# A change to a kernel

A Trainium2 kernel in Tile. Each change is traced through the code before it is run; then its result is given, and at the end why.

## The inputs

From the reference program:

~~~python
D_MODEL = 1024
BATCH = 1
SEQ = 512
DEPTH = 1
N_ATTN_HEADS = 8
HEAD_DIM = 64
ATTN_WIDTH = N_ATTN_HEADS * HEAD_DIM
N_CONV_GROUPS = 8
CONV_GROUP_DIM = 64
CONV_WIDTH = N_CONV_GROUPS * CONV_GROUP_DIM
CONV_KSIZE = 3
D_FF = 2816
Q_BLOCK = 128
N_SUBLAYERS = 3
N_MOD = 3
EPS = 1e-6
FFN_RES_WEIGHT = 0.5
MIX_IN_WIDTH = 3 * CONV_WIDTH + 3 * ATTN_WIDTH + 2 * D_MODEL
CHUNK = 64
PLE_DIM = 256
GMLP_GROUPS = 8
GMLP_GROUP_DIM = 128
GMLP_WIDTH = GMLP_GROUPS * GMLP_GROUP_DIM
GMLP_BLOCK = 128
FOX_HEADS = 16
FOX_HEAD_DIM = 64
FOX_WIDTH = FOX_HEADS * FOX_HEAD_DIM
CONV_WIDTH_2 = 3
N_BRANCH = 2
IN_COLS = 2 * GMLP_WIDTH + 3 * FOX_WIDTH + FOX_HEADS + N_BRANCH * D_MODEL
_drawn_inputs = setup_inputs
def setup_inputs(seed=0):
    out = dict(first_inputs(seed))
    for name, value in second_inputs(seed + 1).items():
        if name != "x":
            out[name + "_2"] = value
    return out
def setup_inputs(seed=0):
    import zlib
    import numpy as np
    out = dict(_drawn_inputs(seed))
    spreads = {}
    factors = {'norm1_g': 8.0,
     'norm2_g': 6.278,
     'b_merge': 8.0,
     'norm3_g': 45.82,
     'norm_mix_g_2': 4.313,
     'gmlp_ln_g_2': 8.0,
     'gmlp_ln_b_2': 8.0,
     'norm_ffn_g_2': 12.215,
     'conv_b_2': 12.459,
     'norm_ple_g_2': 200.0,
     'norm_final_g_2': 22.534,
     'gmlp_b_s_2': 3.014,
     'p_2': 8.0,
     'w_ple_2': 8.0,
     'w_ple_gate_2': 8.0}
    for name, (base, spread) in spreads.items():
        noise = np.random.default_rng([zlib.crc32(name.encode()), seed]).standard_normal(out[name].shape)
        drawn = base * np.exp(spread * noise) if base else spread * noise
        out[name] = __import__('jax').numpy.asarray(drawn.astype(out[name].dtype))
    for name, factor in factors.items():
        out[name] = (out[name] * factor).astype(out[name].dtype)
    return out
~~~

## The kernel

This version passes the check below. Parts that the changes do not touch are left out, as marked.

~~~python
from contextlib import ExitStack, nullcontext
import concourse.bass as bass
import concourse.tile as tile
from concourse import mybir
from concourse.masks import make_identity
from concourse._compat import with_exitstack
F32 = mybir.dt.float32
F32R = mybir.dt.float32r
AF = mybir.ActivationFunctionType
ALU = mybir.AluOpType
P = 128
D = 1024
S = 512
KT = D // P
NB = S // P
FF = 2816
NF = FF // P
EPS = 1e-6
NEG = -1e30
@with_exitstack
def kernel_body(
    ctx: ExitStack, tc: tile.TileContext,
# ... lines 23 to 27 left out
):
    nc = tc.nc
    PSUM = bass.MemoryType.PSUM
    const = ctx.enter_context(tc.tile_pool(name="const", bufs=1))
    wp = ctx.enter_context(tc.tile_pool(name="wp", bufs=2))
    hp = ctx.enter_context(tc.tile_pool(name="hp", bufs=1))
    up = ctx.enter_context(tc.tile_pool(name="up", bufs=KT))
    sp = ctx.enter_context(tc.tile_pool(name="sp", bufs=2))
    ps = ctx.enter_context(tc.tile_pool(name="ps", bufs=4, space=PSUM))
    dr = ctx.enter_context(tc.tile_pool(name="dr", bufs=1, space=bass.MemoryType.DRAM))
    def mm_bank(shape=(P, S)):
        return ps.tile(list(shape), F32, tag="mm", name="mm_ps", bufs=3)
    def z_bank(shape=(P, S)):
        return ps.tile(list(shape), F32, tag="z", name="z_ps")
    def o_bank():
        return ps.tile([P, S], F32, tag="po", name="po_ps", bufs=1)
    ident = const.tile([P, P], F32, name="ident")
    make_identity(nc, ident)
    ones_col = const.tile([P, 1], F32, name="ones_col")
    nc.gpsimd.memset(ones_col, 1.0)
    mhalf = const.tile([P, NB], F32, name="mhalf")
    nc.gpsimd.memset(mhalf, -0.5)
    cols_a = const.tile([P, 88], F32, name="cols_a")
    cols_b = const.tile([P, 120], F32, name="cols_b")
    cols_c = const.tile([P, 132], F32, name="cols_c")
    modc = const.tile([P, 72], F32, name="modc")
    gmod_t = const.tile([P, 3, KT], F32, name="gmod")
    gate_t = const.tile([P, 3, KT], F32, name="gate")
    csil = const.tile([P, KT], F32, name="csil")
    gcomb = const.tile([P, KT], F32, name="gcomb")
    sel = const.tile([P, 1], F32, name="sel_col")
# ... lines 59 to 61 left out
    def set_tables(name):
        tc.keep_in_program_order(nc.scalar.preload_act_table_set(name))
    def row(ap, n):
        return ap.rearrange("(r f) -> r f", f=P)[0:n]
    with tc.tile_pool(name="stage", bufs=1) as stage:
        st_a = stage.tile([88, P], F32, name="st_a")
        st_b = stage.tile([120, P], F32, name="st_b")
        st_c = stage.tile([66, 2, P], F32, name="st_c")
        xs = stage.tile([P, NB, D], F32, name="xs")
        junk = stage.tile([P, D], F32, name="junk")
        ssx = stage.tile([P, NB], F32, name="ssx")
# ... lines 73 to 79 left out
        def raw_tile():
            return wp.tile([P, 8 * 256], F32, tag="raw", name="w_raw")
        def load_w(src, kt, n):
            raw = raw_tile()
            v = raw[:, 0:kt * n].rearrange("p (k n) -> p k n", n=n)
            nc.sync.dma_start(out=v, in_=src.rearrange("(k p) n -> p k n", p=P))
            return raw
        def load_pair(src_a, src_b, kt, n):
            raw = raw_tile()
            v = raw[:, 0:kt * 2 * n].rearrange("p (k two n) -> p k two n", two=2, n=n)
            nc.sync.dma_start(out=v[:, :, 0, :], in_=src_a.rearrange("(k p) n -> p k n", p=P))
            nc.sync.dma_start(out=v[:, :, 1, :], in_=src_b.rearrange("(k p) n -> p k n", p=P))
            return raw
        def load_stack(src_a, src_b, n):
            raw = raw_tile()
            v = raw.rearrange("p (k n) -> p k n", n=n)
            kt = src_a.shape[0] // P
            nc.sync.dma_start(out=v[:, 0:kt, :], in_=src_a.rearrange("(k p) n -> p k n", p=P))
            nc.sync.dma_start(out=v[:, kt:2 * kt, :],
                              in_=src_b.rearrange("(k p) n -> p k n", p=P))
            return raw
        def split_w(src, hi=None, lo=None):
            if hi is None:
                shape = [P, src.shape[1], src.shape[2]]
                hi, lo = (
                    wp.tile([P, 8 * P], F32R, tag=tag, name=tag, bufs=4)[
                        :, 0:shape[1] * shape[2]].rearrange("p (k n) -> p k n", n=shape[2])
                    for tag in ("whi", "wlo"))
            nc.scalar.activation(out=hi, in_=src, func=AF.Copy)
            nc.vector.tensor_tensor(out=lo, in0=src, in1=hi.bitcast(F32), op=ALU.subtract)
            return hi, lo
        def by_feature(raw, kt=KT):
            v = raw[:, 0:kt * 256].rearrange("p (k n) -> p k n", n=256)
            return [split_w(v[:, :, r * P:(r + 1) * P]) for r in range(2)]
        def by_row(raw, kt, n):
            v = raw[:, 0:kt * n].rearrange("p (k n) -> p k n", n=n)
            step = 8 * P // n
            out = []
            for k0 in range(0, kt, step):
                hi, lo = split_w(v[:, k0:k0 + step, :])
                out += [(hi[:, k, :], lo[:, k, :]) for k in range(step)]
            return out
        def proj(acc, w, u, k0=0, cols=slice(0, S)):
            whi, wlo = w
            n = len(u)
            for k in range(n):
                uhi, ulo = u[k]
                a = whi[:, k0 + k, :]
                b = wlo[:, k0 + k, :]
                nc.tensor.matmul(acc, lhsT=a, rhs=uhi[:, cols], start=k == 0, stop=False)
                nc.tensor.matmul(acc, lhsT=a, rhs=ulo[:, cols], start=False, stop=False)
                nc.tensor.matmul(acc, lhsT=b, rhs=uhi[:, cols], start=False, stop=k == n - 1)
        def proj_tok(acc, w, u, t0, c0, n):
            kt = len(u)
            for k in range(kt):
                uhi, ulo = u[k]
                a = uhi[:, t0:t0 + P]
                b = ulo[:, t0:t0 + P]
                wh = w[k][0][:, c0:c0 + n]
                wl = w[k][1][:, c0:c0 + n]
                nc.tensor.matmul(acc, lhsT=a, rhs=wh, start=k == 0, stop=False)
                nc.tensor.matmul(acc, lhsT=a, rhs=wl, start=False, stop=False)
                nc.tensor.matmul(acc, lhsT=b, rhs=wh, start=False, stop=k == kt - 1)
        def split_act(src, pool, tag, bufs=None):
            kw = {} if bufs is None else {"bufs": bufs}
            hi = pool.tile([P, S], F32R, tag=tag + "h", name=tag + "_hi", **kw)
            lo = pool.tile([P, S], F32R, tag=tag + "l", name=tag + "_lo", **kw)
            nc.scalar.activation(out=hi, in_=src, func=AF.Copy)
            nc.vector.tensor_tensor(out=lo, in0=src, in1=hi.bitcast(F32), op=ALU.subtract)
            return hi, lo
        ada_acc = [None]
        def ada_chunk(g, pool):
            q = g % 4
            v = pool.tile([P, KT, 256], F32, tag="adaw", name="ada_w")
            nc.sync.dma_start(out=v, in_=w_ada[0][:, 256 * g:256 * (g + 1)].rearrange(
                "(k p) n -> p k n", p=P))
            if q == 0:
                ada_acc[0] = pool.tile([P, 4, 256], F32, tag="ada", name="ada_acc", bufs=1)
# ... lines 158 to 171 left out
            rows = pool.tile([P, 256], F32, tag="arow", name="ada_rows", bufs=1)
# ... lines 173 to 195 left out
        def shift(sub, j):
            f = (sub * 3) * KT + j
            return modc[:, f:f + 1]
        def gmod(sub, j):
            return gmod_t[:, sub, j:j + 1]
        def gate(sub, j):
            return gate_t[:, sub, j:j + 1]
        h = [hp.tile([P, S], F32, name=f"h{j}") for j in range(KT)]
        ALL = slice(0, S)
        HALVES = (slice(0, S // 2), slice(S // 2, S))
        last_pow = [None]
        def inv_of(ss):
            n = ss.shape[1]
            v = sp.tile([P, NB], F32, tag="var", name="var")[:, 0:n]
            nc.vector.tensor_scalar(out=v, in0=ss, scalar1=1.0 / D, scalar2=EPS, op0=ALU.mult,
                                    op1=ALU.add)
            inv = sp.tile([P, NB], F32, tag="inv", name="inv", bufs=4)[:, 0:n]
            last_pow[0] = nc.gpsimd.tensor_tensor(out=inv, in0=v, in1=mhalf[:, 0:n], op=ALU.pow)
            return inv
        def bcast(inv, bank):
            pb = bank()
            for m in range(inv.shape[1]):
                nc.tensor.matmul(pb[:, m * P:(m + 1) * P],
                                 lhsT=inv[:, m:m + 1].to_broadcast([P, P]), rhs=ident,
                                 start=True, stop=True)
            return pb
        class Stat:
            def __init__(self):
                self.acc = sp.tile([P, S], F32, tag="acc", name="acc", bufs=2)
            def add(self, j, cols=ALL, scale=1.0):
                if j == 0:
                    nc.scalar.activation(out=self.acc[:, cols], in_=h[j][:, cols], func=AF.Square,
                                         scale=scale)
                    return
                sq = sp.tile([P, S], F32, tag="wk", name="sq")
                nc.scalar.activation(out=sq[:, cols], in_=h[j][:, cols], func=AF.Square,
                                     scale=scale)
                nc.vector.tensor_add(out=self.acc[:, cols], in0=self.acc[:, cols],
                                     in1=sq[:, cols])
            def total(self, cols=ALL):
                pv = z_bank()
                m0 = cols.start // P
                n = cols.stop // P - m0
                for m in range(n):
                    self.last = nc.tensor.matmul(
                        pv[:, m:m + 1], lhsT=self.acc[:, (m0 + m) * P:(m0 + m + 1) * P],
                        rhs=ones_col, start=True, stop=True)
                return pv[:, 0:n]
        def new_u():
            return [tuple(up.tile([P, S], F32R, tag=tag, name=tag) for tag in ("uh", "ul"))
                    for _ in range(KT)]
        def modulate(sub, u, pb, cols=ALL):
            for j in range(KT):
                hi, lo = (t[:, cols] for t in u[j])
                t = sp.tile([P, S], F32, tag="wk", name="ut")[:, cols]
                nc.vector.scalar_tensor_tensor(out=t, in0=h[j][:, cols], scalar=gmod(sub, j),
                                               in1=pb[:, 0:cols.stop - cols.start],
                                               op0=ALU.mult, op1=ALU.mult)
                nc.scalar.activation(out=hi, in_=t, func=AF.Identity, bias=shift(sub, j))
                nc.vector.scalar_tensor_tensor(out=lo, in0=t, scalar=shift(sub, j),
                                               in1=hi.bitcast(F32), op0=ALU.add,
                                               op1=ALU.subtract)
        def behind(nxt, j, cols):
            if nxt is None or j < KT - 1 or cols.start == 0:
                return nullcontext()
            return tc.issue_after(nxt.st.last.ins)
        class Modulated:
            def __init__(self, sub):
                self.sub = sub
                self.st = Stat()
                self.pieces = []
            def add(self, j, cols):
                self.st.add(j, cols)
                if j == KT - 1:
                    pb = bcast(inv_of(self.st.total(cols)), z_bank if self.pieces else o_bank)
                    self.pieces.append((pb, cols))
            def operand(self):
                u = new_u()
                for pb, cols in self.pieces:
                    modulate(self.sub, u, pb, cols)
                return u
        def down_tiles(src, kt, by_halves=True):
            pieces = {}
            steps = [(j, ALL) for j in range(KT)]
            if by_halves:
                steps = steps[:6] + [(j, cols) for cols in HALVES for j in range(6, KT)]
            for j, cols in steps:
                q = j // 2
                if q not in pieces:
                    pieces[q] = by_feature(load_w(src[:, 256 * q:256 * (q + 1)], kt, 256), kt)
                yield j, cols, pieces[q][j % 2]
        def scaled(j, g, u=None, cols=ALL):
            if u is None:
                u = tuple(up.tile([P, S], F32R, tag=tag, name=tag) for tag in ("uh", "ul"))
            hi, lo = (t[:, cols] for t in u)
            nc.scalar.activation(out=hi, in_=h[j][:, cols], func=AF.Copy, scale=g[:, j:j + 1])
            nc.vector.scalar_tensor_tensor(out=lo, in0=h[j][:, cols], scalar=g[:, j:j + 1],
                                           in1=hi.bitcast(F32), op0=ALU.mult, op1=ALU.subtract)
            return u
        ple_d = dr.tile([P, NB, D], F32, name="ple_d")
        pin = stage.tile([P, NB, 256], F32, name="pin")
        nc.sync.dma_start(out=pin, in_=p_2[0, 0].rearrange("(m p) e -> p m e", p=P))
        pT = []
# ... lines 299 to 305 left out
        ple = stage.tile([P, NB, D], F32, name="ple")
        def embed(m):
            for hf in range(2):
                pe = mm_bank()
                proj_tok(pe, w, pT, m * P, hf * S, S)
                nc.scalar.activation(out=ple[:, m, hf * S:(hf + 1) * S], in_=pe, func=AF.Copy)
# ... lines 312 to 333 left out
        for half in range(2):
# ... lines 335 to 338 left out
            for kind in range(2):
                c0 = kind * D + 512 * half
                pr = z_bank()
                for kk in range(2):
                    wa = stage.tile([P, 4, 512], F32, tag="wa", name="wa", bufs=4)
# ... lines 344 to 352 left out
                rows = stage.tile([P, 512], F32, tag="rows", name="rows", bufs=2)
# ... lines 354 to 383 left out
    def ffn_first(u, w_gu, w_down, sub, on_final, nxt=None, side=None, early=(), halved=False):
        with tc.tile_pool(name=f"ffn{sub}", bufs=2) as fp:
            for pi, (f0, f1) in enumerate(parts):
                ms = []
                for f in range(f0, f1):
# ... lines 389 to 394 left out
                    hi = fp.tile([P, S], F32R, tag="mh", name="m_hi", bufs=14)
                    lo = fp.tile([P, S], F32R, tag="ml", name="m_lo", bufs=14)
                    for cols in HALVES if halved and f == 0 else (ALL,):
# ... lines 398 to 402 left out
                        sg = fp.tile([P, S], F32, tag="sg", name="sg")[:, 0:n]
                        nc.scalar.activation(out=sg, in_=pg, func=AF.Silu)
                        m = fp.tile([P, S], F32, tag="m", name="m")[:, 0:n]
# ... lines 406 to 424 left out
    def side_ada(f, fp):
        for _ in range(2 if f < 6 else 1):
            if ada_left:
                ada_chunk(ada_left.pop(0), fp)
# ... lines 429 to 433 left out
    CW = 512
    with ExitStack() as mx:
        mp = mx.enter_context(tc.tile_pool(name="mix", bufs=2))
        kp = mx.enter_context(tc.tile_pool(name="mixk", bufs=1))
        negtri = kp.tile([P, P], F32R, name="negtri")
        negones = kp.tile([P, P], F32R, name="negones")
        mask_lt = kp.tile([P, P], F32, name="mask_lt")
        neg_ge = kp.tile([P, P], F32, name="neg_ge")
        tmp = kp.tile([P, P], F32, name="tmpc")
        with tc.issue_after(last_pow[0].ins):
# ... lines 444 to 454 left out
            zero = kp.tile([P, P], F32, name="zero")
            nc.gpsimd.memset(zero, 0.0)
            s_last = [tuple(kp.tile([P, 2 * P], F32R, name=f"s_last{hd}{part}")
# ... lines 458 to 461 left out
        ob = [None] * 4
        cv = [None] * 4
        with tc.tile_pool(name="conv", bufs=2) as cp, tc.tile_pool(name="att", bufs=2) as ap:
            vt = ap.tile([P, NB, CW], F32, name="vt", bufs=1)
# ... lines 466 to 473 left out
            cuts = {}
            def project(jp):
                raw = load_pair(wm[:, 1536 + jp * P:1536 + (jp + 1) * P],
                                wm[:, 2048 + jp * P:2048 + (jp + 1) * P], KT, P)
                wq, wk = by_feature(raw)
                pq = mm_bank()
                proj(pq, wq, u)
                pk = mm_bank()
                proj(pk, wk, u)
                cuts[jp] = stack_qk(nc, ap, pq, pk, 0.125, 4)
            def attend(jp):
# ... lines 485 to 487 left out
                for i in range(NB - 1, -1, -1):
                    for hd in range(2):
                        W = S - i * P
# ... lines 491 to 498 left out
                        e = ap.tile([P, S], F32, tag="e", name="e", bufs=3)[:, 0:W]
# ... lines 500 to 507 left out
                        else:
                            s_hi = ap.tile([P, W], F32R, tag=f"sh{i}{hd}", name="s_hi", bufs=1)
                            s_lo = ap.tile([P, W], F32R, tag=f"sl{i}{hd}", name="s_lo", bufs=1)
# ... lines 511 to 522 left out
                        a = ap.tile([P, W], F32, tag=f"a{i}{hd}", name="a_t", bufs=1)
# ... lines 524 to 526 left out
                for i in range(NB):
                    for hd in range(2):
                        c0 = jp * P + hd * 64
                        nc.tensor.matmul(po[64 * hd:64 * hd + 64, i * P:S],
                                         lhsT=vt[:, i, c0:c0 + 64], rhs=at[i][hd],
                                         start=i == 0, stop=i == NB - 1, skip_group_check=True)
                ob[jp] = mp.tile([P, S], F32, tag="o", name="o", bufs=4)
                nc.vector.tensor_copy(out=ob[jp], in_=po)
            taps = {}
            def conv_step(n):
# ... lines 537 to 539 left out
                for r in range(2):
# ... lines 541 to 543 left out
                    if seg == 0:
                        cc = cp.tile([P, S], F32, tag="cc", name="cc")
                        nc.scalar.activation(out=cc, in_=pc, func=AF.Copy)
                        taps[r] = cc
                    elif seg == 1:
                        vp = cp.tile([P, S + 2], F32, tag="vp", name="vp")
                        nc.gpsimd.memset(vp[:, 0:2], 0.0)
                        nc.vector.tensor_mul(out=vp[:, 2:S + 2], in0=taps[r], in1=pc)
                        y = mp.tile([P, S], F32, tag="y", name="y", bufs=4)
                        wt = [cols_b[:, 16 + 4 * k + j:17 + 4 * k + j] for k in range(3)]
                        nc.scalar.activation(out=y, in_=vp[:, 0:S], func=AF.Copy, scale=wt[0])
                        for k in (1, 2):
                            nc.vector.scalar_tensor_tensor(out=y, in0=vp[:, k:k + S],
# ... lines 557 to 563 left out
            steps = iter(range(6))
            for jp in range(4):
                if jp < 3:
                    project(jp + 1)
                attend(jp)
                for _ in range((1, 1, 2, 2)[jp]):
                    conv_step(next(steps))
        with tc.tile_pool(name="mrg", bufs=2) as gp:
            cv = [split_act(t, gp, "cv", 4) for t in cv]
            ob = [split_act(t, gp, "o", 4) for t in ob]
            mg = []
            for q in range(4):
# ... lines 576 to 578 left out
                for r in range(2):
# ... lines 580 to 584 left out
                    for br, src in ((0, cv), (1, ob)):
                        pg = mm_bank()
                        proj(pg, w[br], u)
                        sg = gp.tile([P, S], F32, tag="sg", name="sg")
# ... lines 589 to 595 left out
                        else:
                            nc.vector.tensor_add(out=sg, in0=sg, in1=tot)
                            mg.append(split_act(sg, gp, "mg", KT))
            nxt = Modulated(2)
            for j, cols, w in down_tiles(w_out[0], KT):
# ... lines 601 to 608 left out
    O_V, O_Q, O_K, O_F, O_G = 4096, 2048, 3072, 5120, 5136
    wf = const.tile([P, KT, 16], F32, name="wf")
    tc.keep_in_program_order(nc.sync.dma_start(
        out=wf, in_=wi[:, O_F:O_F + 16].rearrange("(k p) n -> p k n", p=P)))
    wfg = const.tile([P, KT, 32], F32, name="wfg")
# ... lines 614 to 617 left out
    sel16 = const.tile([P, 16], F32, name="sel16")
# ... lines 619 to 624 left out
    def end_of_first(j, cols):
        st1.add(j, cols)
        st2.add(j, cols, g_fin[:, j:j + 1])
        if u2[j] is None:
            u2[j] = tuple(up.tile([P, S], F32R, tag=tag, name=tag) for tag in ("uh", "ul"))
        scaled(j, gcomb, u2[j], cols)
    ffn_first(u, ffn2_w_gu[0], ffn2_w_down[0], 2, end_of_first, halved=True)
    u = u2
    def bcast_sb(inv, pool):
        pb = bcast(inv, o_bank)
        t = pool.tile([P, S], F32, tag="invb", name="invb", bufs=1)
        nc.scalar.activation(out=t, in_=pb, func=AF.Copy)
        return t
    set_tables("natural_log_exp_and_others")
    with ExitStack() as mx:
        with ExitStack() as ax:
            mp = mx.enter_context(tc.tile_pool(name="mix2", bufs=1, side="right"))
            m1 = [mp.tile([P, S], F32, name=f"m1_{j}") for j in range(KT)]
            zv0 = mp.tile([P, NB, 256], F32, name="zv0")
            op = ax.enter_context(tc.tile_pool(name="o2", bufs=5))
            ob = []
            with tc.tile_pool(name="att2", bufs=2) as ap:
                kp = ap
                vts = []
                pvs = {}
                def value_weights(q):
                    vts.append(op.tile([P, NB, 256], F32, tag="vo", name="vt"))
                    return by_row(load_w(wi[:, O_V + 256 * q:O_V + 256 * (q + 1)], KT, 256),
                                  KT, 256)
                def value(q, m, w):
                    pvs[m] = mm_bank()
                    proj_tok(pvs[m][:, 0:256], w, u, m * P, 0, 256)
                def value_out(q, m):
                    nc.scalar.activation(out=vts[q][:, m, :], in_=pvs.pop(m)[:, 0:256],
                                         func=AF.Copy, scale=invt[:, m:m + 1])
                w = value_weights(0)
                for m in range(2):
                    value(0, m, w)
                v1 = sp.tile([P, NB], F32, tag="var", name="v1")
                nc.vector.tensor_scalar(out=v1, in0=st1.total(), scalar1=1.0 / D, scalar2=EPS,
                                        op0=ALU.mult, op1=ALU.add)
                vt2 = sp.tile([P, NB], F32, tag="ss2", name="vt2")
# ... lines 667 to 669 left out
                invt = const.tile([P, NB], F32, name="invt")
                nc.gpsimd.tensor_tensor(out=invt, in0=vt2, in1=mhalf, op=ALU.pow)
                inv1 = sp.tile([P, NB], F32, tag="inv", name="inv1", bufs=4)
                nc.gpsimd.tensor_tensor(out=inv1, in0=v1, in1=mhalf, op=ALU.pow)
                pf = z_bank()
                for k in range(KT):
                    g = k % 4
                    nc.tensor.matmul(pf[32 * g:32 * g + 32, :], lhsT=wfg[:, k, :], rhs=h[k],
                                     start=k < 4, stop=k >= 4, skip_group_check=True)
                fg = kp.tile([P, S], F32, tag="q32", name="fg", bufs=1)
                nc.vector.tensor_copy(out=fg, in_=pf)
# ... lines 681 to 686 left out
                for m in range(NB):
                    nc.tensor.matmul(pf[:, 16 * m:16 * m + 16], lhsT=fg[:, m * P:(m + 1) * P],
                                     rhs=sel16, start=True, stop=True)
                value(0, 3, w)
                value_out(0, 3)
                mge = kp.tile([P, 1, P], F32, name="mge", bufs=1)
# ... lines 693 to 696 left out
                triu = kp.tile([P, P], F32, name="triu", bufs=1)
                ones = kp.tile([P, P], F32, name="ones", bufs=1)
                nc.gpsimd.memset(ones, 1.0)
                nc.gpsimd.affine_select(out=triu, in_=ones, pattern=[[1, P]],
                                        compare_op=ALU.is_ge, fill=0.0, base=0,
                                        channel_multiplier=-1)
                bfb = kp.tile([P, 16], F32, name="bfb", bufs=1)
                nc.gpsimd.dma_start(out=bfb, in_=b_f_2[0:1, :].to_broadcast([P, 16]))
                fl = kp.tile([P, NB, 16], F32, name="fl", bufs=1)
# ... lines 706 to 709 left out
                lf = kp.tile([P, NB, 16], F32, name="lf", bufs=1)
# ... lines 711 to 713 left out
                nc.vector.scalar_tensor_tensor(out=lf, in0=fl, scalar=0.0, in1=lf, op0=ALU.min,
                                               op1=ALU.subtract)
                pb = bcast(inv1, o_bank)
                for j in range(KT):
                    nc.vector.scalar_tensor_tensor(out=h[j], in0=h[j], scalar=g_fin[:, j:j + 1],
                                                   in1=pb, op0=ALU.mult, op1=ALU.mult)
                def values(q):
                    w = value_weights(q)
                    for m in range(NB):
                        value(q, m, w)
                        value_out(q, m)
                values(1)
                pcum = z_bank()
                for m in range(NB):
                    for b in range(m + 1):
                        nc.tensor.matmul(pcum[:, 16 * m:16 * m + 16],
                                         lhsT=triu if b == m else ones, rhs=lf[:, b, :],
                                         start=b == 0, stop=b == m)
                cum = kp.tile([P, NB, 16], F32, name="cum", bufs=1)
# ... lines 733 to 737 left out
                cumt = kp.tile([16, S], F32, name="cumt", bufs=1)
                nc.vector.tensor_copy(out=cumt, in_=pct[0:16, :])
                cum_d = dr.tile([16, S], F32, name="cum_d")
                nc.gpsimd.dma_start(out=cum_d, in_=cumt)
                values(3)
                parts_of = {}
                outs = {}
                def project(jp):
                    raw = load_pair(wi[:, O_Q + jp * P:O_Q + (jp + 1) * P],
                                    wi[:, O_K + jp * P:O_K + (jp + 1) * P], KT, P)
                    wq, wk = by_feature(raw)
                    pq = mm_bank()
                    proj(pq, wq, u)
                    q32 = ap.tile([P, S], F32, tag="q32", name="q32", bufs=1)
                    nc.vector.tensor_mul(out=q32, in0=pq, in1=invb)
                    pk = mm_bank()
                    proj(pk, wk, u)
                    k32 = ap.tile([P, S], F32, tag="k32", name="k32", bufs=1)
                    nc.vector.tensor_mul(out=k32, in0=pk, in1=invb)
                    parts_of[jp] = stack_qk(nc, ap, q32, k32, -0.125, 4)
                def scores(head):
                    qs, k1, k2 = (t[head % 2] for t in parts_of[head // 2])
                    cb = ap.tile([P, S], F32, tag="cb", name="cb")
                    nc.gpsimd.dma_start(out=cb, in_=cum_d[head:head + 1, :].to_broadcast([P, S]))
                    cm = ap.tile([P, NB, P], F32, tag="cm", name="cm")
                    nc.gpsimd.tensor_add(out=cm, in0=cb.rearrange("p (n s) -> p n s", s=P),
                                         in1=mge.to_broadcast([P, NB, P]))
                    probs = []
                    low = ap.tile([P, NB], F32, tag="low", name="low")
                    off = ap.tile([P, NB], F32, tag="off", name="off")
                    sms = ap.tile([P, NB], F32, tag="sms", name="sms")
                    for i in range(NB):
                        W = (i + 1) * P
                        N = max(W, 256)
                        z = z_bank()
                        nc.tensor.matmul(z[:, 0:N], lhsT=qs[:, i * P:W], rhs=k1[:, 0:N],
                                         start=True, stop=False)
                        nc.tensor.matmul(z[:, 0:N], lhsT=qs[:, i * P:W], rhs=k2[:, 0:N],
                                         start=False, stop=True)
                        sc = ap.tile([P, W], F32, tag=f"sc{i}", name="sc")
                        if i:
                            nc.vector.tensor_tensor_reduce(
                                out=sc[:, 0:W - P], in0=z[:, 0:W - P], in1=cb[:, 0:W - P],
                                scale=1.0, scalar=3e38, op0=ALU.add, op1=ALU.min,
                                accum_out=off[:, i:i + 1])
                        nc.vector.tensor_tensor_reduce(
                            out=sc[:, W - P:W], in0=z[:, W - P:W], in1=cm[:, i, :],
                            scale=1.0, scalar=off[:, i:i + 1] if i else 3e38, op0=ALU.add,
                            op1=ALU.min, accum_out=low[:, i:i + 1])
                        probs.append(sc)
                    peak = ap.tile([P, NB], F32, tag="peak", name="peak")
                    nc.vector.tensor_sub(out=peak, in0=cum[:, :, head], in1=low)
                    nc.vector.tensor_sub(out=peak, in0=cum[:, :, head], in1=peak)
                    for i in range(NB):
                        nc.scalar.activation(out=probs[i], in_=probs[i], func=AF.Exp,
                                             scale=-1.0, bias=peak[:, i:i + 1],
                                             accum_out=sms[:, i:i + 1])
                    return probs, sms
                def weigh(head, probs, sms):
                    jp, hd = divmod(head, 2)
                    c0 = 64 * (head % 4)
                    nc.vector.reciprocal(out=sms, in_=sms)
                    for i in range(NB):
# ... lines 801 to 803 left out
                    if hd == 0:
                        outs[jp] = o_bank()
                    po = outs[jp]
                    for b in range(NB):
                        px = z_bank()
                        W = S - b * P
                        for i in range(b, NB):
                            nc.tensor.transpose(px[:, (i - b) * P:(i - b + 1) * P],
                                                probs[i][:, b * P:(b + 1) * P], ident)
                        pT = ap.tile([P, W], F32, tag=f"pT{b}", name="pT", bufs=1)
                        if b % 2 == 0:
                            nc.scalar.activation(out=pT, in_=px[:, 0:W], func=AF.Copy)
                        else:
                            nc.vector.tensor_copy(out=pT, in_=px[:, 0:W])
                        nc.tensor.matmul(po[64 * hd:64 * hd + 64, b * P:S],
                                         lhsT=vts[head // 4][:, b, c0:c0 + 64], rhs=pT,
                                         start=b == 0, stop=b == NB - 1, skip_group_check=True)
                    if hd == 0:
                        return
                    if jp % 2 == 0:
                        outs["o"] = op.tile([P, 2, S], F32, tag="vo", name="o")
                    nc.vector.tensor_copy(out=outs["o"][:, jp % 2, :], in_=po)
                    ob.append(outs["o"][:, jp % 2, :])
                project(0)
                ready = None
                for head in range(16):
                    now = scores(head)
                    if ready is not None:
                        weigh(head - 1, *ready)
                    ready = now
                    if head % 2 == 0 and head < 14:
                        project(head // 2 + 1)
                def gate_b(j):
                    if j % 2 == 0:
                        gw[0] = by_feature(load_w(wi[:, O_G + D + P * j:O_G + D + P * (j + 2)],
                                                  KT, 256))
                    pg = mm_bank()
                    proj(pg, gw[0][j % 2], u)
                    nc.vector.tensor_mul(out=m1[j], in0=pg, in1=invb)
# ... lines 843 to 847 left out
            vp = vx.enter_context(tc.tile_pool(name="gv2", bufs=2, side="right"))
            wsr = vp.tile([P, 8, P], F32, tag="big", bufs=1, name="wsr")
            nc.gpsimd.dma_start(out=wsr, in_=gmlp_w_s_2[0].rearrange("g t s -> t g s"))
            wsT = vp.tile([P, 8, P], F32, name="wsT", bufs=1)
            for half in range(2):
                px = z_bank((P, 4, P))
                for g in range(4):
                    nc.tensor.transpose(px[:, g, :], wsr[:, 4 * half + g, :], ident)
                nc.vector.tensor_copy(out=wsT[:, 4 * half:4 * half + 4, :], in_=px)
            nc.gpsimd.memset(wsT[64:128, :, 0:64], 0.0)
            lng = vp.tile([P, D], F32, tag="big", bufs=1, name="lng")
            nc.gpsimd.dma_start(out=lng, in_=gmlp_ln_g_2[0:1, :].to_broadcast([P, D]))
            zv = vp.tile([P, NB, D], F32, name="zv", bufs=1)
            for q in range(4):
                raw = load_w(wi[:, D + 256 * q:D + 256 * (q + 1)], KT, 256)
                w = by_row(raw, KT, 256)
                for m in range(NB):
                    pv = mm_bank()
                    proj_tok(pv[:, 0:256], w, u, m * P, 0, 256)
                    nc.scalar.activation(out=zv[:, m, 256 * q:256 * (q + 1)] if q else zv0[:, m],
                                         in_=pv[:, 0:256], func=AF.Copy,
                                         scale=invt[:, m:m + 1])
            mv = vp.tile([P, NB, 2], F32, name="mv", bufs=1)
            var = vp.tile([P, NB], F32, name="lvar", bufs=1)
            rstd = vp.tile([P, NB], F32, name="rstd", bufs=1)
            for m in range(NB):
# ... lines 874 to 877 left out
                bs = vp.tile([P, 2, 6], F32, tag="bs", name="bs")
# ... lines 879 to 885 left out
                nc.vector.tensor_scalar(out=zv[:, m, :], in0=zv[:, m, :],
                                        scalar1=mv[:, m, 0:1], scalar2=rstd[:, m:m + 1],
                                        op0=ALU.subtract, op1=ALU.mult)
                nc.gpsimd.tensor_mul(out=zv[:, m, :], in0=zv[:, m, :], in1=lng)
            lnb = vp.tile([P, D], F32, tag="big", bufs=1, name="lnb")
# ... lines 891 to 893 left out
            with tc.tile_pool(name="mb2", bufs=2) as gp:
                ob = [split_act(t, gp, "o", 8) for t in ob]
                for q in range(4):
                    wb = by_feature(load_w(w_branch_b_2[0][:, 256 * q:256 * (q + 1)], KT,
                                             256))
                    for r in range(2):
                        j = 2 * q + r
                        nc.scalar.activation(out=m1[j], in_=m1[j], func=AF.Sigmoid)
                        py = mm_bank()
                        proj(py, wb[r], ob)
                        nc.vector.tensor_mul(out=m1[j], in0=m1[j], in1=py)
        with ExitStack() as gx:
            agp = gx.enter_context(tc.tile_pool(name="ga2", bufs=8))
            av = []
            with tc.tile_pool(name="gm2", bufs=2) as gp:
                bsb = gp.tile([P, 8, P], F32, name="bsb", bufs=1)
# ... lines 910 to 912 left out
                for q in range(4):
                    w = by_feature(load_w(wi[:, 256 * q:256 * (q + 1)], KT, 256))
                    for r in range(2):
# ... lines 916 to 918 left out
                        zu = gp.tile([P, S], F32, tag="zu", name="zu")
# ... lines 920 to 922 left out
                        for n in range(NB):
                            nc.tensor.matmul(pm[:, n, :], lhsT=zv[:, n, g * P:(g + 1) * P],
                                             rhs=wsT[:, g, :], start=True, stop=True)
                        mixed = gp.tile([P, NB, P], F32, tag="mixed", name="mixed")
                        nc.vector.tensor_add(out=mixed, in0=pm,
                                             in1=bsb[:, g:g + 1, :].to_broadcast([P, NB, P]))
                        nc.vector.tensor_mul(out=zu, in0=zu,
                                             in1=mixed.rearrange("p n t -> p (n t)"))
                        av.append(split_act(zu, agp, "a"))
            vx.close()
            mgp = gx.enter_context(tc.tile_pool(name="mg2", bufs=8))
            with tc.tile_pool(name="ma2", bufs=2) as gp:
                mg = []
                for q in range(4):
# ... lines 937 to 940 left out
                    for r in range(2):
# ... lines 942 to 944 left out
                        sg = gp.tile([P, S], F32, tag="sg", name="sg")
# ... lines 946 to 950 left out
                        nc.vector.tensor_add(out=sg, in0=sg, in1=m1[j])
                        mg.append(split_act(sg, mgp, "mg"))
                st = Stat()
                un = []
                for q in range(4):
                    w = by_feature(load_w(w_out_2[0][:, 256 * q:256 * (q + 1)], KT, 256))
                    for r in range(2):
# ... lines 958 to 961 left out
                        st.add(j)
                        un.append(scaled(j, g_ffn))
    u = un
    invb = bcast_sb(inv_of(st.total()), sp)
    st = Stat()
    un = [None] * KT
    def end_of_ffn(j, cols):
        st.add(j, cols)
        un[j] = scaled(j, g_ple, un[j], cols)
    with tc.tile_pool(name="ffnb", bufs=2) as fp:
        wu = w_up_2[0]
        for pi, (f0, f1) in enumerate(parts):
            ms = []
            for f in range(f0, f1):
# ... lines 976 to 979 left out
                for br in range(2):
                    pu = mm_bank()
                    proj(pu, w[br], u)
                    xp = fp.tile([P, S + 2], F32, tag="xp", name="xp")
# ... lines 984 to 986 left out
                    y = fp.tile([P, S], F32, tag=f"y{br}", name="y")
# ... lines 988 to 1008 left out
    with tc.tile_pool(name="fin", bufs=2) as fp:
        pl = fp.tile([P, NB, D], F32, name="pl", bufs=1)
        nc.gpsimd.dma_start(out=pl, in_=ple_d)
        gfb = fp.tile([P, D], F32, name="gfb", bufs=1)
        nc.gpsimd.dma_start(
            out=gfb, in_=norm_final_g_2.rearrange("(o n) -> o n", o=1).to_broadcast([P, D]))
        xt = fp.tile([P, NB, D], F32, name="xt", bufs=1)
        ss = fp.tile([P, NB, 4], F32, name="ss", bufs=1)
        sums = fp.tile([P, NB], F32, name="sums", bufs=1)
        for q in range(4):
            cs = slice(256 * q, 256 * (q + 1))
            w = by_row(load_w(w_ple_gate_2[0][:, cs], KT, 256), KT, 256)
            for m in range(NB):
# ... lines 1022 to 1031 left out
                sg = fp.tile([P, 256], F32, tag="sg", name="sg", bufs=4)
# ... lines 1033 to 1035 left out
                sq = fp.tile([P, 256], F32, tag="sq", name="sq")
# ... lines 1037 to 1047 left out
                iv = fp.tile([P, 1], F32, tag="iv", name="iv")
# ... lines 1049 to 1060 left out
def stack_qk(nc, pool, q, k, scale, bufs=4):
    qs, k1, k2 = [], [], []
    for hd in range(2):
        own = slice(64 * hd, 64 * hd + 64)
        oth = slice(64 - 64 * hd, 128 - 64 * hd)
        a = pool.tile([P, S], F32R, tag="qs", name="qs", bufs=bufs)
        nc.scalar.activation(out=a[own], in_=q[own], func=AF.Copy, scale=scale)
        nc.vector.scalar_tensor_tensor(out=a[oth], in0=q[own], scalar=scale,
                                       in1=a[own].bitcast(F32), op0=ALU.mult, op1=ALU.subtract)
        b = pool.tile([P, S], F32R, tag="k1", name="k1", bufs=bufs)
        d = pool.tile([P, S], F32R, tag="k2", name="k2", bufs=bufs)
        nc.scalar.activation(out=b[own], in_=k[own], func=AF.Copy)
        nc.scalar.activation(out=b[oth], in_=b[own].bitcast(F32), func=AF.Copy)
        nc.vector.tensor_tensor(out=d[own], in0=k[own], in1=b[own].bitcast(F32),
                                op=ALU.subtract)
        nc.vector.tensor_copy(out=d[oth], in_=d[own].bitcast(F32))
        qs.append(a)
        k1.append(b)
        k2.append(d)
    return qs, k1, k2
_INS = ['x', 'c', 'w_ada', 'b_ada', 'norm1_g', 'ffn1_w_gu', 'ffn1_w_down', 'norm2_g', 'w_mix_in',
# ... lines 1082 to 1086 left out
_OUTS = [((1, 512, 1024), 'float32')]
def kernel(**inputs):
# ... lines 1089 to 1095 left out
    for name in _INS:
        a = _np.ascontiguousarray(inputs[name])
        arrays[f"in_{name}_dram"] = a
        args.append(nc.dram_tensor(f"in_{name}_dram", a.shape, _mybir.dt.from_np(a.dtype), kind="ExternalInput").ap())
    for i, (shape, dtype) in enumerate(_OUTS):
        dt = _mybir.dt.from_np(_np.dtype(dtype))
        args.append(nc.dram_tensor(f"out_{i}_dram", shape, dt, kind="ExternalOutput").ap())
# ... lines 1103 to 1108 left out
~~~

## The check

Each version is built for the chip and then run in the instruction-level simulator with its race detector on. The run must end, and the outputs must be finite and agree with the reference within bounds. A version can fail by a data race, a semaphore race, a deadlock, NaN or inf, wrong values, a read of memory that it has not written, or a refusal by the build. The simulator fills memory that was never written with NaN and refuses most reads of bytes that still belong to an earlier tile. Tile gives a tile its slot at its first write; tiles of one tag take their slots in the order in which the code first writes them, while other ready work may be reordered; a deadlock over slots is found when the kernel is built.

## Change 1, to the kernel above

~~~diff
--- before.py
+++ after.py
@@ -742,6 +742,19 @@
                 values(3)
                 parts_of = {}
                 outs = {}
+                zero = kp.tile([P, P], F32, name="zero2", bufs=1)
+                nc.gpsimd.memset(zero, 0.0)
+                vsplit = [kp.tile([P, NB, 192], F32R, name=f"vsplit{hd}", bufs=1)
+                          for hd in range(2)]
+                last_p = [[kp.tile([P, 2 * P], F32R, name=f"last_p{hd}{part}", bufs=1)
+                           for part in range(2)] for hd in range(2)]
+                for hd in range(2):
+                    z0 = 128 * (1 - hd)
+                    for b in range(NB):
+                        nc.vector.tensor_copy(out=vsplit[hd][:, b, z0:z0 + 64],
+                                              in_=zero[:, 0:64])
+                    for t in last_p[hd]:
+                        nc.vector.tensor_copy(out=t[:, 0:P], in_=zero)
                 def project(jp):
                     raw = load_pair(wi[:, O_Q + jp * P:O_Q + (jp + 1) * P],
                                     wi[:, O_K + jp * P:O_K + (jp + 1) * P], KT, P)
@@ -801,29 +814,47 @@
                         nc.vector.tensor_scalar(out=probs[i], in0=probs[i],
                                                 scalar1=sms[:, i:i + 1], scalar2=None,
                                                 op0=ALU.mult)
-                    if hd == 0:
-                        outs[jp] = o_bank()
-                    po = outs[jp]
+                    own = slice(64 * hd, 64 * hd + 64)
+                    main = slice(64 - 64 * hd, 128 - 64 * hd)
+                    vs = vsplit[hd]
+                    v = vts[head // 4][:, :, c0:c0 + 64]
+                    lo0 = 128 * hd
+                    nc.scalar.activation(out=vs[:, :, 64:128], in_=v, func=AF.Copy)
+                    nc.vector.tensor_tensor(out=vs[:, :, lo0:lo0 + 64], in0=v,
+                                            in1=vs[:, :, 64:128].bitcast(F32), op=ALU.subtract)
+                    both = slice(64 * hd, 64 * hd + P)
+                    single = slice(64 - 64 * hd, 64 - 64 * hd + P)
+                    po = o_bank()
                     for b in range(NB):
                         px = z_bank()
                         W = S - b * P
                         for i in range(b, NB):
                             nc.tensor.transpose(px[:, (i - b) * P:(i - b + 1) * P],
                                                 probs[i][:, b * P:(b + 1) * P], ident)
-                        pT = ap.tile([P, W], F32, tag=f"pT{b}", name="pT", bufs=1)
-                        if b % 2 == 0:
-                            nc.scalar.activation(out=pT, in_=px[:, 0:W], func=AF.Copy)
+                        if b < NB - 1:
+                            ph, pl = (ap.tile([P, W], F32R, tag=f"p{part}{b}", name="pT",
+                                              bufs=1) for part in "hl")
+                            pad = 0
                         else:
-                            nc.vector.tensor_copy(out=pT, in_=px[:, 0:W])
-                        nc.tensor.matmul(po[64 * hd:64 * hd + 64, b * P:S],
-                                         lhsT=vts[head // 4][:, b, c0:c0 + 64], rhs=pT,
-                                         start=b == 0, stop=b == NB - 1, skip_group_check=True)
-                    if hd == 0:
-                        return
-                    if jp % 2 == 0:
+                            ph, pl = last_p[hd]
+                            pad = P
+                        nc.scalar.activation(out=ph[:, pad:pad + W], in_=px[:, 0:W],
+                                             func=AF.Copy)
+                        nc.vector.tensor_tensor(out=pl[:, pad:pad + W], in0=px[:, 0:W],
+                                                in1=ph[:, pad:pad + W].bitcast(F32),
+                                                op=ALU.subtract)
+                        q0 = b * P - pad
+                        nc.tensor.matmul(po[:, q0:S], lhsT=vs[:, b, both], rhs=ph,
+                                         start=b == 0, stop=False)
+                        nc.tensor.matmul(po[:, q0:S], lhsT=vs[:, b, single], rhs=pl,
+                                         start=False, stop=b == NB - 1)
+                    if head % 4 == 0:
                         outs["o"] = op.tile([P, 2, S], F32, tag="vo", name="o")
-                    nc.vector.tensor_copy(out=outs["o"][:, jp % 2, :], in_=po)
-                    ob.append(outs["o"][:, jp % 2, :])
+                    o = outs["o"][:, jp % 2, :]
+                    nc.scalar.activation(out=o[own], in_=po[main], func=AF.Copy)
+                    nc.vector.tensor_add(out=o[own], in0=o[own], in1=po[own])
+                    if hd:
+                        ob.append(o)
                 project(0)
                 ready = None
                 for head in range(16):
~~~

### Trace

1. Hunks in diff order.
   - Hunk 1, before `project`: adds `zero2` [P,128] F32, two `vsplit{hd}` [P,4,192] F32R and four `last_p{hd}{part}` [P,256] F32R. All use `bufs=1` in `kp`, which is `ap` (pool `att2`). Zero fills come from GpSimd and VectorE.
   - Hunk 2, in `weigh`: drops the `pT{b}` tags and adds `ph{b}`/`pl{b}` for b = 0..2. It splits V into `vs`, takes `po = o_bank()` once per head, runs two F32R matmuls per b over all 128 output partitions, allocates tag `vo` at `head % 4 == 0`, and evacuates `po` in two instructions.

2. Column layout of `vs`. For hd=0, `z0`=128, hi sits at 64:128 and lo at 0:64.
   - `both`=0:128 gives po[0:64]=lo·ph and po[64:128]=hi·ph. `single`=64:192 adds hi·pl to po[0:64] and zero to po[64:128].
   - `main`=64:128 and `own`=0:64, so `o[own]` = hi·ph + lo·ph + hi·pl.
   - For hd=1, `z0`=0 and lo is at 128:192. `both`=64:192 gives hi below and lo above; `single`=0:128 gives zero below and hi above. `main`=0:64.
   - The sum is right for both parities; only lo·pl is dropped, as in `proj`.

3. Is every byte of these operands written before it is read? The three 64-column bands of `vsplit` are filled by the zero copy, the ACT copy `vs[:, :, 64:128]` and the subtract at `lo0`. For b=3, `pad`=128 and W=128: columns 0:128 of `last_p` come from `tensor_copy(out=t[:, 0:P], in_=zero)` and 128:256 from the split. The preamble closes the question.

4. Accumulation in the `po` bank. For b=0, q0=0 and `start=True` covers 512 columns and all four quadrants. Then b=1 covers 128:512, b=2 covers 256:512, and b=3 has q0=384-128=256, so 256:512 with zeros over 256:384. The Trainium skill's PSUM page says a `first_mm` matmul clears the bits of the whole bank on the quadrants written and later ones add where bits are set. Every later column was written at b=0, so the sums are correct. `skip_group_check=True` is gone; one group now starts and stops on the same bank with nothing interleaved, and no printed line shows a check that it breaks.

5. Operand legality.
   - `nc.scalar.activation(out=o[own], in_=po[main])` moves 64 partitions to the other half, as `b[oth]` from `b[own]` does in `stack_qk`.
   - `tensor_add` has one PSUM input, `po[own]`, and its SBUF input `o[own]`.
   - The split reads `px` from PSUM and `ph` from SBUF, again one PSUM input.
   - GpSimd only memsets `zero2`, in SBUF.

6. Could the `vo` ring of 5 slots lock up? `vts` holds four and `o` for heads 0..3 the fifth. At head 4 the next `o` takes `vts[0]`, whose last reads are the split of head 3, earlier in program order. Heads 8 and 12 take `vts[1]` and `vts[2]` after heads 7 and 11. `po` has one slot, freed by the two evacuations of the previous head. No cycle appears.

7. Growth in SBUF, bytes per partition.
   - New: `zero2` 512; `vsplit` 2·4·192·4 = 6144; `last_p` 4·1024 = 4096; `ph`/`pl` 2·(2048+1536+1024) = 9216. Sum 19968.
   - Gone: `pT0..3` 2048+1536+1024+512 = 5120.
   - Net +14848. Does `att2` have that much left? Its neighbours must be added.

8. Pools live around `att2`, small tiles padded to 32 bytes.
   - `const`: ident 512, ones_col and mhalf 64, cols_a/b/c 352+480+544, modc 288, gmod and gate 192, csil/gcomb/sel 96, wf 512, wfg 1024, sel16 64, invt 32: 4160.
   - `wp`: raw 2·8192, `whi` 4·4096, `wlo` 4·4096: 49152.
   - `hp`: 8·2048 = 16384.
   - `up`: two tags, 8 slots each of 2048: 32768.
   - `sp`: acc 4096, wk 4096, var 64, inv 128, ss2 64: 8448.
   - `mix2`: m1 16384 plus zv0 4096: 20480.
   - `o2`: 5·4096 = 20480.
   - Sum: 151872.

9. `att2` itself after the change.
   - q32 2048, k32 2048, cumt 2048, mge/triu/ones 1536, bfb 64, fl/lf/cum 768: 8512.
   - qs, k1, k2 at four slots each: 24576.
   - cb 4096, cm 4096, and low/off/sms/peak 256: 8448.
   - sc0..3 at two slots: 2·5120 = 10240.
   - These come to 51776. Before, `pT` makes 56896; after, 19968 makes 71744.
   - Total before: 208768. Total after: 223616. Tiles in omitted lines only raise both; `invb` alone is 2048 more (`bcast_sb` allocates [P,S] F32, and `project` reads it here).

10. Limit: the Trainium skill's SBUF page gives 224 KiB active on trn2 less 16 KiB of DMA descriptor scratch, about 208 KiB = 212992. The earlier version at 210816 with `invb` fits with about 2 KiB over. The new one at 225664 exceeds it by 12672; even without `invb` it exceeds by 10624.

11. Can anything be counted twice, or share space?
    - `stage` and the pools of the first layer are closed by their `with` blocks and are not in the sum.
    - `hp`, `up`, `wp`, `sp` and `const` are entered on `ctx` and stay open. `h` is read here by `lhsT=wfg[:, k, :], rhs=h[k]`, `u` by `proj`, and `m1`/`zv0` were allocated on the other side of the same memory.
    - The `mb2` phase cross-checks the limit: 4160+49152+16384+32768+10496+20480+20480, plus gv2's big 4096, wsT 4096, zv 16384 and small tiles, plus split `o` 32768, gives about 211300, again just under 212992.
    - The sums and the limit agree, so the overrun stands.

12. Weighing: dataflow, column layout, PSUM accumulation and slot order all close. The SBUF sum does not. Allocation takes place at build time whatever the schedule, so the forecast is that the build will refuse the kernel for lack of space in `att2`. The remaining doubt is the exact usable size and how pools are packed.

Verdict before the run: the build refuses it (chance of passing: 9 in 100).

### Result

The version was refused by the build.

~~~text
ValueError: Not enough space for pool "att2" with 70.0625 kb per partition, max_allocated=0 in MemoryType.SB. There was 57.53125 kb per partition left
  Pool allocated at kernel.py:646
  line 1135, in kernel: kernel_body(tc, *args)
~~~

## Trying a fix

Steps 7 to 10 found it. Step 9's 71744 bytes are the message's 70.0625 kb for att2; 57.53125 kb, or 58912 bytes, were left. A repair must save 12832 bytes, slightly more than step 10's 12672, by shortening rings while keeping the split operands.

~~~diff
--- before.py
+++ after.py
@@ -768,10 +768,10 @@
                     k32 = ap.tile([P, S], F32, tag="k32", name="k32", bufs=1)
                     nc.vector.tensor_mul(out=k32, in0=pk, in1=invb)
-                    parts_of[jp] = stack_qk(nc, ap, q32, k32, -0.125, 4)
+                    parts_of[jp] = stack_qk(nc, ap, q32, k32, -0.125, 3)
                 def scores(head):
                     qs, k1, k2 = (t[head % 2] for t in parts_of[head // 2])
                     cb = ap.tile([P, S], F32, tag="cb", name="cb")
                     nc.gpsimd.dma_start(out=cb, in_=cum_d[head:head + 1, :].to_broadcast([P, S]))
-                    cm = ap.tile([P, NB, P], F32, tag="cm", name="cm")
+                    cm = ap.tile([P, NB, P], F32, tag="cm", name="cm", bufs=1)
                     nc.gpsimd.tensor_add(out=cm, in0=cb.rearrange("p (n s) -> p n s", s=P),
                                          in1=mge.to_broadcast([P, NB, P]))
@@ -833,5 +833,5 @@
                                                 probs[i][:, b * P:(b + 1) * P], ident)
                         if b < NB - 1:
-                            ph, pl = (ap.tile([P, W], F32R, tag=f"p{part}{b}", name="pT",
+                            ph, pl = (ap.tile([P, W], F32R, tag=f"p{part}", name="pT",
                                               bufs=1) for part in "hl")
                             pad = 0
~~~

Three qs/k1/k2 slots save 6144 bytes, one cm slot 2048, and one ph and one pl slot across b 5120: 13312 in all. The pool becomes 58432, leaving 480 bytes. At each project call only the odd head's older operands remain live beside the two new ones, so three slots suffice; the other reuses follow earlier readers. The remaining risk is a hidden fault in the narrowing po groups or float32r operands. Chance of passing: 83 in 100.

The patched version passed the check.

The pass confirms that the patched pool fits and that the shorter rings cause no deadlock or race in the simulator; it was not run on a chip. It cures the fault and keeps the whole change, giving up possible overlap from the fourth qs/k1/k2 slot, the second `cm` slot and the separate slots per `b`. No cut was tested alone. The forecast's "At each project call" is false for `project(0)`, which has no older operands.

## Why change 1 failed

The rule is that a pool must fit, as a whole, in the space per partition that the pools still open leave when it is allocated. It comes from the allocator, which refuses the pool at build time whatever the schedule. Before the change `att2` needed 56896 bytes, and the space left had 2016 to spare; that margin alone protected the four-slot rings and the double `cm`. The change's net growth of 14848 used it up.

On a chip. The build refuses this version, so no program exists and nothing reaches a chip.

The trace in hindsight. Steps 7 to 10 decided it. Step 9's total is exact, so the omitted lines add no bytes to this pool (a tile no larger than the largest on a tag already counted would add none), and `invb` lies outside it. One number is loose: step 11's "about 211300" recounts as 211488 with the printed `gv2` small tiles (bs 128, mv, lvar and rstd 32 each), still under 212992.

Step 10's overrun was 160 short. Step 12 had left a doubt over the exact usable size, so the gap is likely there. The doubt over usable size is settled as far as the verdict needs.

The refusal did not test steps 2 to 6. The patched version's pass bears out in the simulator the column layout, the PSUM accumulation and the `vo` order, which the patch left as they were.

To carry over. When a change gives a pool tiles with new names or tags, more slots for a tag, or a larger tile, add up that pool in bytes per partition, slots times largest tile per tag, add the other pools still open, and compare the sum with the usable size.
